# A change to a kernel

A Trainium2 kernel in raw Bass. Each change is traced through the code before it is run; then its result is given, and at the end why.

## The inputs

From the reference program:

~~~python
D_MODEL = 1024
BATCH = 1
SEQ = 256
DEPTH = 2
MLSTM_HEADS = 4
MLSTM_QK_DIM = 128
MLSTM_V_DIM = 256
MLSTM_CHUNK = 64
CONV_K = 4
SB_HEADS = 16
SB_HEAD_DIM = D_MODEL // SB_HEADS
Q_BLOCK = 128
N_EXPERTS = 64
TOP_K = 8
N_GROUPS = 8
TOPK_GROUPS = 4
EXPERT_FF = 128
SHARED_FF = 256
ROUTED_SCALE = 2.5
EPS = 1e-6
MLSTM_QK = MLSTM_HEADS * MLSTM_QK_DIM
MLSTM_V = MLSTM_HEADS * MLSTM_V_DIM
SB_WIDTH = SB_HEADS * SB_HEAD_DIM
IN_WIDTH = 2 * MLSTM_QK + 2 * MLSTM_V + 2 * MLSTM_HEADS + 3 * SB_WIDTH + 2 * D_MODEL
kernel_name = 'hybrid_mlstm_stickbreak_moe'
_drawn_inputs = setup_inputs
def setup_inputs(seed: int = 0) -> dict:
    key = jax.random.key(seed)
    ks = jax.random.split(key, 24)
    nrm = lambda k, shape, sc: jax.random.normal(k, shape, jnp.float32) * sc
    E, F, FS = N_EXPERTS, EXPERT_FF, SHARED_FF
    return {
        'x': nrm(ks[0], (BATCH, SEQ, D_MODEL), 1.0),
        'c': nrm(ks[1], (BATCH, D_MODEL), 1.0),
        'ada_w': nrm(ks[2], (DEPTH, D_MODEL, 6 * D_MODEL), 0.5 * D_MODEL ** -0.5),
        'ada_b': nrm(ks[3], (DEPTH, 6 * D_MODEL), 0.02),
        'norm1_w': 1.0 + nrm(ks[4], (DEPTH, D_MODEL), 0.05),
        'w_in': nrm(ks[5], (DEPTH, D_MODEL, IN_WIDTH), D_MODEL ** -0.5),
        'conv_w': nrm(ks[6], (DEPTH, CONV_K, 2 * MLSTM_QK), CONV_K ** -0.5),
        'conv_b': nrm(ks[7], (DEPTH, 2 * MLSTM_QK), 0.02),
        'm_igate_b': nrm(ks[8], (DEPTH, MLSTM_HEADS), 0.1),
        'm_fgate_b': 3.0 + nrm(ks[9], (DEPTH, MLSTM_HEADS), 0.5),
        'm_norm_w': 1.0 + nrm(ks[10], (DEPTH, MLSTM_V), 0.05),
        'w_proj_a': nrm(ks[11], (DEPTH, MLSTM_V, D_MODEL), MLSTM_V ** -0.5),
        'w_proj_b': nrm(ks[12], (DEPTH, SB_WIDTH, D_MODEL), SB_WIDTH ** -0.5),
        'w_out': nrm(ks[13], (DEPTH, D_MODEL, D_MODEL), D_MODEL ** -0.5),
        'norm2_w': 1.0 + nrm(ks[14], (DEPTH, D_MODEL), 0.05),
        'router_w': nrm(ks[15], (DEPTH, D_MODEL, E), D_MODEL ** -0.5),
        'router_b': nrm(ks[16], (DEPTH, E), 0.01),
        'w_gate': nrm(ks[17], (DEPTH, E, D_MODEL, F), D_MODEL ** -0.5),
        'w_up': nrm(ks[18], (DEPTH, E, D_MODEL, F), D_MODEL ** -0.5),
        'w_down': nrm(ks[19], (DEPTH, E, F, D_MODEL), F ** -0.5),
        'sh_gate': nrm(ks[20], (DEPTH, D_MODEL, FS), D_MODEL ** -0.5),
        'sh_up': nrm(ks[21], (DEPTH, D_MODEL, FS), D_MODEL ** -0.5),
        'sh_down': nrm(ks[22], (DEPTH, FS, D_MODEL), FS ** -0.5),
        'final_norm_w': 1.0 + nrm(ks[23], (D_MODEL,), 0.05),
    }
def setup_inputs(seed=0):
    import zlib
    import numpy as np
    out = dict(_drawn_inputs(seed))
    spreads = {}
    factors = {'conv_b': 4.56, 'm_igate_b': 64.0}
    for name, (base, spread) in spreads.items():
        noise = np.random.default_rng([zlib.crc32(name.encode()), seed]).standard_normal(out[name].shape)
        drawn = base * np.exp(spread * noise) if base else spread * noise
        out[name] = __import__('jax').numpy.asarray(drawn.astype(out[name].dtype))
    for name, factor in factors.items():
        out[name] = (out[name] * factor).astype(out[name].dtype)
    return out
~~~

## The kernel

This version passes the check below. Parts that the changes do not touch are left out, as marked.

~~~python
from contextlib import ExitStack
import concourse.bass as bass
from concourse import mybir
F32 = mybir.dt.float32
F32R = mybir.dt.float32r
ALU = mybir.AluOpType
ACT = mybir.ActivationFunctionType
AX = mybir.AxisListType
P = 128
EPS = 1e-6
ROUTED_SCALE = 2.5
TOP_K, TOPK_GROUPS, N_GROUPS = 8, 4, 8
RING = 4
AHEAD = RING - 1
MASKED = -1e30
FAR = 3e38
# ... lines 17 to 23 stand in the diff
def hold(eng, sem):
    eng.sem_inc(sem, 1)
class Steps:
    def __init__(self, eng, sem, per_layer):
        self.eng, self.sem, self.per_layer = eng, sem, per_layer
        self.base, self.k = 0, 0
    def at(self, base):
        self.base, self.k = base, 0
# ... lines 32 to 36 left out
    def link(self, ins):
        self.count(ins)
        self.wait_for(self.k)
def trunk(nc, x, c, ada_w, ada_b, norm1_w, w_in, conv_w, conv_b, m_igate_b, m_fgate_b, m_norm_w,
          w_proj_a, w_proj_b, w_out, norm2_w, router_w, router_b, w_gate, w_up, w_down,
          sh_gate, sh_up, sh_down, final_norm_w, gates_dram, out):
    _, T, D = x.shape
    L = ada_w.shape[0]
    TB, KB = T // P, D // P
    E, FF = w_gate.shape[1], w_gate.shape[3]
    H = m_igate_b.shape[1]
    QK = conv_w.shape[2] // (2 * H)
    V = w_proj_a.shape[1] // H
    DH = 64
    NPAIR = D // (2 * DH)
# ... lines 52 to 55 left out
    EG = E // N_GROUPS
    CAUSAL = T + P
    PAIRS_IT, SB_U = 4, 16
    SBQ = [1, 4, 8, 12]
    ML_U = 8
    PJ_U = 4
# ... lines 62 to 65 left out
    g_out = g_pj + KB // 2 * PJ_U // RING
    g_moe = g_out + 3
    g_post = g_moe + E * 3 // RING
    GL = g_post + 1
    NVAL = NPAIR // 2 + H
    with ExitStack() as ctx:
        def sb(name, shape, dt=F32):
            return ctx.enter_context(nc.sbuf_tensor(name, shape, dt))
        def sem(name):
            return ctx.enter_context(nc.semaphore(name))
        PS = ctx.enter_context(nc.psum_tensor("PS", [P, 8, 512], F32))
# ... lines 77 to 81 left out
        x_sb = sb("x_sb", [P, TB, D])
        h_hi = sb("h_hi", [P, KB, T], F32R)
        h_lo = sb("h_lo", [P, KB, T], F32R)
        hm_hi = sb("hm_hi", [P, KB, T], F32R)
        hm_lo = sb("hm_lo", [P, KB, T], F32R)
        hs_hi = sb("hs_hi", [P, KB, T], F32R)
# ... lines 88 to 94 stand in the diff
        h_full = gb_sb[:, 0:4, :].rearrange("p (a b) t -> p a (b t)", a=2)
        zt = sb("zt", [P, 2, CAUSAL])
        sp = sb("sp", [P, 2, CAUSAL])
        sp_hi = sb("sp_hi", [P, 2, CAUSAL], F32R)
        sp_lo = sb("sp_lo", [P, 2, CAUSAL], F32R)
# ... lines 100 to 105 stand in the diff
        v_hi = sb("v_hi", [P, TB, VA], F32R)
        v_lo = sb("v_lo", [P, TB, VA], F32R)
        sv_hi = sb("sv_hi", [P, TB, 2 * P], F32R)
        sv_lo = sb("sv_lo", [P, TB, 2 * P], F32R)
        qk_pad = sb("qk_pad", [P, 2, NT - 1 + T])
        conv = sb("conv", [P, 2, T])
        sig = sb("sig", [P, 2, T])
        mo_sb = sb("mo_sb", [P, 2, T])
# ... lines 114 to 116 left out
        ident = sb("ident", [P, P])
        ident_r = sb("ident_r", [P, P], F32R)
        ones = sb("ones", [P, P])
        negmask = sb("negmask", [P, P], F32R)
        negtri = sb("negtri", [P, P], F32R)
        negones = sb("negones", [P, P], F32R)
# ... lines 123 to 126 left out
        NROW = NT * KB + 2 * KB
        par_rows = sb("par_rows", [NROW, P])
        par = sb("par", [P, NROW])
# ... lines 130 to 135 left out
        st = sb("st", [P, 8, 2])
        rb = sb("rb", [P, E])
        sc = sb("sc", [P, TB, E])
        sel = sb("sel", [P, TB, E])
        rep = sb("rep", [P, TB, E])
        gts = sb("gts", [P, TB, E])
        m8 = sb("m8", [P, TB, N_GROUPS, 8])
        gp = sb("gp", [P, TB, 16])
# ... lines 144 to 150 stand in the diff
        r_i, r_f, r_b, r_m, r_t, r_e = rows
        w_s0, w_s1 = M_sb, att[:].rearrange("p a b -> p (a b)")[:, 0:H * P].rearrange("p (h t) -> p h t", h=H)
        S_f, S_hi, S_lo = sp[:, 0, :], sp_hi[:, 0, :], sp_lo[:, 0, :]
# ... lines 154 to 170 left out
        adan_used = sem("adan_used")
# ... lines 172 to 178 stand in the diff
        h_ready = sem("h_ready")
# ... lines 180 to 189 left out
        g_ready = sem("g_ready")
        qkhi_ready = sem("qkhi_ready")
        qk_ready = sem("qk_ready")
        vhi_ready = sem("vhi_ready")
        v_ready = sem("v_ready")
        z_done = sem("z_done")
        ln_ready = sem("ln_ready")
# ... lines 197 to 200 left out
        att_ready = sem("att_ready")
# ... lines 202 to 226 left out
        sg_ready = sem("sg_ready")
# ... lines 228 to 235 stand in the diff
        gT_stored = sem("gT_stored")
# ... lines 237 to 243 left out
        dve_step = sem("dve_step")
        pool_held, pe_held, dve_held = sem("pool_held"), sem("pe_held"), sem("dve_held")
# ... lines 246 to 253 stand in the diff
            def load(src, g, i, width=1024):
# ... lines 255 to 327 left out
        def _(pool):
# ... lines 329 to 385 left out
            with pool.Fori(0, L) as l:
# ... lines 387 to 401 left out
                load_small(g1_sb[:], ada_b[ds(l), 2 * D:3 * D].to_broadcast([P, D]))
                load_small(rb[:], router_b[ds(l), :].to_broadcast([P, E]))
                assert len(small) == N_SMALL
                pool.wait_ge(mix_added, l * 8 + 4)
                hold(pool, pool_held)
                pool.dma_start(g2_sb[:], ada_b[ds(l), 5 * D:6 * D].to_broadcast([P, D])).then_inc(g2_loaded, 16)
                conditioning(l, 1)
                pool.wait_ge(w_ready, l * (2 * H) + 2 * H)
                hold(pool, pool_held)
# ... lines 411 to 414 left out
                pool.wait_ge(gT_ready, l * 1 + 1)
                hold(pool, pool_held)
                pool.dma_start(gates_dram, gT).then_inc(gT_stored, 16)
# ... lines 418 to 452 left out
        def _(act):
            act.wait_ge(c_loaded, 16)
            nc.scalar.activation(c_sb[:, 1, :], c_sb[:, 0, :], ACT.Sigmoid).then_inc(sig_ready, 1)
            def split(g, i, width=1024):
                act.wait_ge(unit_used, g * RING + i + 1)
                act.wait_ge(raw_loaded[i % RING], (g + i // RING + 1) * 16)
                nc.scalar.activation(w_hi[:, i % RING, 0:width], raw[:, i % RING, 0:width], ACT.Copy
# ... lines 460 to 483 stand in the diff
                act.wait_ge(row_v, l * 3 + 3)
                nc.scalar.activation(r_t, r_t, ACT.Exp, scale=-1.0).then_inc(row_a, 1)
# ... lines 486 to 488 left out
                nc.scalar.activation(r_e, r_e, ACT.Exp, scale=-1.0).then_inc(row_a, 1)
                with act.Fori(0, NPAIR // PAIRS_IT) as it:
                    gi = g + g_sb + it * (SB_U // RING)
# ... lines 492 to 499 stand in the diff
                        act.wait_ge(av_done, n + 1)
                        for a in range(2):
                            q = slice(a * DH, (a + 1) * DH)
                            nc.scalar.activation(hs_hi[q, ds(jj), :],
                                                 PS[q, 3:4, a * T:(a + 1) * T], ACT.Copy).then_inc(hshi_ready, 1)
                    def ga_part(i, jj, bank=2):
                        split(gi, i + AHEAD)
                        used(gi, i)
                        nc.scalar.activation(ga_sb[:, ds(jj), :], PS[:, bank:bank + 1, 0:T], ACT.Copy).then_inc(g_evac, 1)
                    for j in range(PAIRS_IT):
                        n, u = pr + j, SBQ[j]
                        split(gi, u + AHEAD)
                        split(gi, u + 1 + AHEAD)
                        used(gi, u + 1)
                        nc.scalar.activation(qk_hi[:, 0, :], PS[:, 0, 0:T], ACT.Copy, scale=DH ** -0.5
                                             ).then_inc(qkhi_ready, 1)
                        nc.scalar.activation(qk_hi[:, 1, :], PS[:, 0, T:2 * T], ACT.Copy).then_inc(qkhi_ready, 1)
                        if j:
                            par2 = (j - 1) % 2
                            att_part(n - 1)
                        split(gi, u + 2 + AHEAD)
                        if j % 2:
                            used(gi, u + 2)
# ... lines 523 to 529 stand in the diff
                        act.wait_ge(ln_ready, n * 3 + 2)
                        nc.scalar.activation(zt[:], zt[:], ACT.Ln, bias=1.0).then_inc(ln_ready, 1)
# ... lines 532 to 534 left out
                    par2 = (PAIRS_IT - 1) % 2
# ... lines 536 to 543 left out
                for h in range(H):
                    nc.scalar.activation(w_s1[:, h, :], M_sb[:, h, P:T], ACT.Exp, bias=ucol[:, 1, h:h + 1],
                                         scale=-1.0).then_inc(w_ready, 1)
# ... lines 547 to 585 left out
                with act.Fori(0, KB // 2) as it:
                    gi = g + g_pj + it * (PJ_U // RING)
                    for b in range(2):
# ... lines 589 to 591 left out
                        nc.scalar.activation(sig[:, 0, :], ga_sb[:, ds(it * 2 + b), :].rearrange("p a t -> p (a t)"),
                                             ACT.Sigmoid).then_inc(sg_ready, 1)
                        nc.scalar.activation(sig[:, 1, :], gb_sb[:, ds(it * 2 + b), :].rearrange("p a t -> p (a t)"),
                                             ACT.Sigmoid).then_inc(sg_ready, 1)
                        split(gi, 2 * b + 2 + AHEAD)
                        act.wait_ge(yf_ready, n + 3)
                        nc.scalar.activation(h_hi[:, ds(it * 2 + b), :], y1.rearrange("p (a t) -> p a t", a=1),
# ... lines 599 to 609 stand in the diff
                    used(gi, i)
                    nc.scalar.activation(sig[:, par, :], PS[:, 6 + par, 0:T], ACT.Silu).then_inc(silu_ready, 1)
                    act.wait_ge(hid_full, n + 4)
                    nc.scalar.activation(hid_hi[:, par, :], conv[:, par, :], ACT.Copy).then_inc(hidhi_ready, 1)
                split(g + g_out, 11 + AHEAD)
                hidden(l * EV, 1, g + g_out, 11)
                with act.Fori(0, E // EXP_IT) as it:
                    gi = g + g_moe + it * 3
                    for e in range(EXP_IT):
                        split(gi, 3 * e + AHEAD)
                        split(gi, 3 * e + 1 + AHEAD)
                        hidden(l * EV + it * EXP_IT + (e + 1), e % 2, gi, 3 * e + 1)
# ... lines 622 to 629 stand in the diff
            link = steps.link
# ... lines 631 to 633 left out
            dve.sem_inc(yf_ready, 2)
            dve.sem_inc(hm_ready, 1)
            dve.sem_inc(y_ready, 1)
            dve.sem_inc(hid_full, 3)
            dve.wait_ge(x_loaded, 16)
            dve.sem_inc(mix_added, 4)
            dve.wait_ge(sig_ready, 1)
            v.tensor_tensor(cond[:], c_sb[:, 0, :], c_sb[:, 1, :], ALU.mult).then_inc(row_v, 1)
# ... lines 642 to 650 left out
            def split(g, i, width=1024):
                dve.wait_ge(hi_ready, g * RING + i + 1)
                s = i % RING
                v.tensor_tensor(w_lo[:, s, 0:width], raw[:, s, 0:width], w_hi[:, s, 0:width].bitcast(F32),
                                ALU.subtract).then_inc(lo_ready, 1)
            def used(g, i):
                dve.wait_ge(unit_used, g * RING + (i + 1 + RING))
            def rsqrt(a, y, t):
                link(v.tensor_scalar(y.bitcast(mybir.dt.int32), a.bitcast(mybir.dt.int32), -0.5, 1597463007.0,
                                     ALU.mult, ALU.add))
                for i in range(3):
                    link(v.scalar_tensor_tensor(t, y, -0.5, y, ALU.mult, ALU.mult))
# ... lines 663 to 676 stand in the diff
                        dve.wait_ge(h_ready, n * 4 + (b - 1))
# ... lines 678 to 697 left out
            with dve.Fori(0, L) as l:
# ... lines 699 to 728 left out
                with dve.Fori(0, NPAIR // PAIRS_IT) as it:
                    gi = g + g_sb + it * (SB_U // RING)
                    pr = l * NPAIR + it * PAIRS_IT
                    def att_part(n):
                        dve.wait_ge(atthi_ready, n + 1)
                        v.tensor_tensor(att_lo[:], att[:], att_hi[:].bitcast(F32), ALU.subtract).then_inc(attlo_ready, 1)
# ... lines 735 to 741 left out
                    for j in range(PAIRS_IT):
                        n, u = pr + j, SBQ[j]
                        split(gi, u + AHEAD)
                        split(gi, u + 1 + AHEAD)
                        dve.wait_ge(qkhi_ready, l * (2 * NPAIR + H) + (it * (2 * PAIRS_IT) + 2 * j) + 2)
                        v.scalar_tensor_tensor(qk_lo[:, 0, :], PS[:, 0, 0:T], DH ** -0.5, qk_hi[:, 0, :].bitcast(F32),
                                               ALU.mult, ALU.subtract)
                        v.tensor_tensor(qk_lo[:, 1, :], PS[:, 0, T:2 * T], qk_hi[:, 1, :].bitcast(F32),
                                        ALU.subtract).then_inc(qk_ready, 1)
                        if j:
                            att_part(n - 1)
                        split(gi, u + 2 + AHEAD)
                        if j % 2:
                            dve.wait_ge(vhi_ready, l * NVAL + it * (PAIRS_IT // 2) + (j // 2 + 1))
                            v.tensor_tensor(sv_lo[:].rearrange("p a b -> p (a b)"), PS[:, 1, :],
# ... lines 757 to 763 stand in the diff
                        dve.wait_ge(sphi_ready, n + 1)
                        v.tensor_tensor(sp_lo[:], sp[:], sp_hi[:].bitcast(F32), ALU.subtract).then_inc(splo_ready, 1)
# ... lines 766 to 783 left out
                with dve.Fori(0, H) as it:
# ... lines 785 to 808 left out
                    dve.wait_ge(sig_ready, n + 2)
                    link(v.scalar_tensor_tensor(conv[:, 0, :], conv[:, 0, :], QK ** -0.5, sig[:, 0, :],
                                                ALU.mult, ALU.mult))
                    v.tensor_tensor(conv[:, 1, :], conv[:, 1, :], sig[:, 1, :], ALU.mult).then_inc(qkf_ready, 1)
                    dve.wait_ge(qkhi_ready, l * (2 * NPAIR + H) + it + (2 * NPAIR + 1))
                    v.tensor_tensor(qk_lo[:], conv[:], qk_hi[:].bitcast(F32), ALU.subtract).then_inc(qk_ready, 1)
                    dve.wait_ge(vhi_ready, l * NVAL + it + (NPAIR // 2 + 1))
                    v.tensor_tensor(v_lo[:, :, 0:V], PS[:, 1, :].rearrange("p (a v) -> p a v", v=V),
                                    v_hi[:, :, 0:V].bitcast(F32), ALU.subtract).then_inc(v_ready, 1)
# ... lines 818 to 863 left out
                with dve.Fori(0, KB // 2) as it:
                    gi = g + g_pj + it * (PJ_U // RING)
                    steps.at(l * ND + n_ada + it * 4)
                    for b in range(2):
# ... lines 868 to 875 left out
                        v.tensor_tensor(y1, y1, y2, ALU.add).then_inc(yf_ready, 1)
                        dve.wait_ge(yhi_ready, n + 1)
                        v.tensor_tensor(h_lo[:, ds(it * 2 + b), :], y1.rearrange("p (a t) -> p a t", a=1),
                                        h_hi[:, ds(it * 2 + b), :].bitcast(F32), ALU.subtract).then_inc(y_ready, 1)
                n_pj = n_ada + KB // 2 * 4
                steps.at(l * ND + n_pj)
# ... lines 882 to 903 stand in the diff
                    for q in range(N_GROUPS):
                        ins = v.max(m8[:, t, q, :], sel[:, t, q * EG:(q + 1) * EG])
# ... lines 906 to 917 left out
# ... lines 918 to 929 stand in the diff
                link(ins)
                hold(dve, dve_held)
# ... lines 932 to 942 left out
                def hidden(n, par, gate):
                    dve.wait_ge(silu_ready, n + 1)
                    ins = v.tensor_tensor(conv[:, par, :], sig[:, par, :], PS[:, 6 + par, T:2 * T], ALU.mult)
                    if gate is not None:
                        link(ins)
                        ins = v.tensor_tensor(conv[:, par, :], conv[:, par, :], gate_b[:, gate, :], ALU.mult)
                    ins.then_inc(hid_full, 1)
# ... lines 950 to 959 stand in the diff
                    steps.at(l * ND + n_moe + it * EXP_IT)
                    for e in range(EXP_IT):
                        split(gi, 3 * e + AHEAD)
                        split(gi, 3 * e + 1 + AHEAD)
                        if e % 2 == 0:
                            dve.wait_ge(gate_loaded[e // 2], (l * (E // EXP_IT) + it + 1) * 16)
                        hidden(l * EV + it * EXP_IT + (e + 1), e % 2, e)
                        split(gi, 3 * e + 2 + AHEAD)
                n_post = n_moe + E
# ... lines 969 to 977 stand in the diff
                                              h_full[:, h, :], ALU.add)
                        ins.then_inc(mix_added, 1)
                        dve.wait_ge(mix_added, l * 8 + (9 + 2 * t + h))
# ... lines 981 to 984 left out
            dve.wait_ge(par_loaded, (L * N_SMALL + 1) * 16)
# ... lines 986 to 990 left out
        def _(pe):
            mm = nc.tensor.matmul
            pe.sem_inc(unit_used, RING)
            pe.wait_ge(consts, N_CONST)
            def three(out, a, b, start, stop, check=False):
# ... lines 996 to 1001 stand in the diff
                return [w[:, s, 0:nk * n].rearrange("p (k n) -> p k n", n=n) for w in (w_hi, w_lo)]
            def feat_major(g, i, out, rhs=None):
                w = unit(g, i, P)
                rh, rl = rhs or (h_hi, h_lo)
                for k in range(KB):
                    ins = three(out, (w[0][:, k, :], w[1][:, k, :]), (rh[:, k, :], rl[:, k, :]), k == 0, k == KB - 1)
                ins.then_inc(unit_used, 1)
            def token_major(g, i, q):
                w = unit(g, i, V, 4)
                for t in range(TB):
                    for k in range(4):
                        kk = 4 * q + k
                        ins = three(PS[:, 1, t * V:(t + 1) * V],
                                    (h_hi[:, kk, t * P:(t + 1) * P], h_lo[:, kk, t * P:(t + 1) * P]),
                                    (w[0][:, k, :], w[1][:, k, :]), kk == 0 and t == 0, kk == KB - 1)
# ... lines 1017 to 1026 stand in the diff
                for k in range(KB):
                    ins = mm(PS[:, bank, out_col + k:out_col + k + 1], ada_acc[:, off + k:off + D:KB], ones[:, 0:1],
# ... lines 1029 to 1035 left out
            with pe.Fori(0, L) as l:
# ... lines 1037 to 1045 left out
                for a in range(2):
                    for k in range(KB):
                        if a == 0 and k % 2 == 0:
                            pe.wait_ge(h_ready, l * 8 + (k // 2 + 1))
# ... lines 1050 to 1053 left out
                with pe.Fori(0, NPAIR // PAIRS_IT) as it:
                    gi = g + g_sb + it * (SB_U // RING)
# ... lines 1056 to 1092 stand in the diff
                        feat_major(gi, u, PS[:, 0, 0:T])
                        feat_major(gi, u + 1, PS[:, 0, T:2 * T])
# ... lines 1095 to 1119 left out
                with pe.Fori(0, H) as it:
# ... lines 1121 to 1125 left out
                    token_major(gi, 3, 0)
# ... lines 1127 to 1136 stand in the diff
                    pe.wait_ge(s_ready, n + 2)
                    pe.wait_ge(g_ready, l * 2 + 1)
                    for t in range(TB):
                        for s in range(t + 1):
                            col = t * P if s == 0 else T
# ... lines 1142 to 1164 left out
                for i in range(8):
# ... lines 1166 to 1168 left out
                    for t in range(TB):
                        bank = (6 if i < 4 else 0) + t
                        for k in range(2):
# ... lines 1172 to 1187 stand in the diff
                    feat_major(g, i + 1, PS[:, 6 + par, T:2 * T])
                def down(g, i, n, par, stop=False):
                    w = unit(g, i, 512, 2)
                    pe.wait_ge(hid_ready, n + 1)
                    for t in range(TB):
                        for h in range(2):
# ... lines 1194 to 1216 stand in the diff
        "w_proj_a", "w_proj_b", "w_out", "norm2_w", "router_w", "router_b", "w_gate", "w_up", "w_down",
# ... lines 1218 to 1235 left out
~~~

## The check

Each version is built for the chip and then run in the instruction-level simulator with its race detector on. The run must end, and the outputs must be finite and agree with the reference within bounds. A version can fail by a data race, a semaphore race, a deadlock, NaN or inf, wrong values, a read of memory that it has not written, or a refusal by the build. The simulator fills memory that was never written with NaN and refuses most reads of bytes that still belong to an earlier tile.

## Change 1, to the kernel above

~~~diff
--- before.py
+++ after.py
@@ -17,7 +17,7 @@
 N_SMALL = 11
 N_CONST = 17
 N_HEAD = 22
-STEPS = 227
+STEPS = 230
 LEXP = "natural_log_exp_and_others"
 def ds(i, n=1):
     return bass.ds(i, n)
@@ -88,7 +88,7 @@
         hs_lo = sb("hs_lo", [P, KB, T], F32R)
         ga_sb = sb("ga_sb", [P, KB, T])
         gb_sb = sb("gb_sb", [P, KB, T])
-        xn = ga_sb[:].rearrange("p a b -> p (a b)").rearrange("p (t d) -> p t d", t=TB)
+        squares = ga_sb[:].rearrange("p a b -> p (a b)").rearrange("p (t d) -> p t d", t=TB)
         g1_sb = sb("g1_sb", [P, D])
         g2_sb = sb("g2_sb", [P, D])
         ada0_raw = [ada_raw[:, 0, :], ada_raw[:, 1, :], gb_sb[:].rearrange("p a b -> p (a b)")]
@@ -100,6 +100,8 @@
         att = sb("att", [P, 2, CAUSAL])
         att_hi = sb("att_hi", [P, 2, CAUSAL], F32R)
         att_lo = sb("att_lo", [P, 2, CAUSAL], F32R)
+        ztf, spf, spf_hi, spf_lo, attf, attf_hi, attf_lo = [w[:].rearrange("p a b -> p (a b)") for w in (
+            zt, sp, sp_hi, sp_lo, att, att_hi, att_lo)]
         qk_hi = sb("qk_hi", [P, 2, T], F32R)
         qk_lo = sb("qk_lo", [P, 2, T], F32R)
         VA = V + 2
@@ -144,7 +146,8 @@
         gr = sb("gr", [P, TB, 16])
         t8 = sb("t8", [P, TB, 8])
         gm = sb("gm", [P, 2, TB, N_GROUPS])
-        gT = mo_sb[0:E, 0, :]
+        gT, scT = mo_sb[0:E, 0, :], mo_sb[0:E, 1, :]
+        diag = sig[:, :, 0:P]
         row_keep = [conv[0:H, 0, :], conv[0:H, 1, :], mo_sb[0:H, 1, :]]
         rows = [sp[0:H, 0, 0:T], att[0:H, 0, 0:T], sp[0:H, 1, 0:T], att[0:H, 1, 0:T],
                 zt[0:H, 0, 0:T], zt[0:H, 1, 0:T]]
@@ -172,7 +175,7 @@
         g2_loaded = sem("g2_loaded")
         consts = sem("consts")
         ss_done = sem("ss_done")
-        xn_ready = sem("xn_ready")
+        diag_ready = sem("diag_ready")
         tr_done = sem("tr_done")
         hf_ready = sem("hf_ready")
         hhi_ready = sem("hhi_ready")
@@ -228,8 +231,10 @@
         yf_ready = sem("yf_ready")
         yhi_ready = sem("yhi_ready")
         y_ready = sem("y_ready")
+        bank_done = sem("bank_done")
         mix_added = sem("mix_added")
         rt_ready = sem("rt_ready")
+        sc_turned = sem("sc_turned")
         gts_ready = sem("gts_ready")
         gt_done = sem("gt_done")
         gT_ready = sem("gT_ready")
@@ -246,8 +251,10 @@
         EV = E + 2
         ND = STEPS
         block = ctx.enter_context(nc.Block())
-        def dram_rows(w, l):
-            return w[ds(l)].rearrange("o a b -> (o a) b")
+        BY_ROWS = [(0, 0), (0, 1), (1, 0), (1, 1)]
+        BY_HALVES = [(0, 0), (1, 0), (0, 1), (1, 1)]
+        def scores_bank(par):
+            return PS[:, 4 + 2 * par:6 + 2 * par, :].rearrange("p a b -> p (a b)")[:, 0:2 * CAUSAL]
         @block.sync
         def _(sp_e):
             sp_e.dma_start(x_sb[:], x.rearrange("o (t p) d -> p (o t) d", p=P)).then_inc(x_loaded, 16)
@@ -460,24 +467,23 @@
                                      ).then_inc(hi_ready, 1)
             def used(g, i):
                 act.wait_ge(unit_used, g * RING + (i + 1 + RING))
-            def norm_in(n, whole=None):
-                for t in range(TB):
-                    if whole:
-                        act.wait_ge(mix_added, whole[t])
-                    nc.scalar.activation(xn[:, t, :], x_sb[:, t, :], ACT.Square,
-                                         accum_out=st[:, 0, t:t + 1]).then_inc(ss_done, 1)
+            def norm_in(order, whole):
+                for t, h in order:
+                    act.wait_ge(mix_added, whole)
+                    whole = whole + 1
+                    nc.scalar.activation(squares[:, t, h * 512:(h + 1) * 512], x_sb[:, t, h * 512:(h + 1) * 512],
+                                         ACT.Square, accum_out=st[:, h, t:t + 1]).then_inc(ss_done, 1)
             def norm_hi(n):
                 for b in range(4):
                     act.wait_ge(hf_ready, n * 4 + (b + 1))
                     nc.scalar.activation(h_hi[:, 2 * b:2 * b + 2, :], h_full[:, b % 2, :].rearrange(
                         "p (k t) -> p k t", t=T), ACT.Copy).then_inc(hhi_ready, 1)
-            act.wait_ge(mix_added, 4)
             with act.Fori(0, L) as l:
                 g = l * GL
                 split(g, 0, 2 * H * KB)
                 split(g, 1)
                 split(g, 2)
-                norm_in(l * 2, [l * 8 + 2, l * 8 + 4])
+                norm_in(BY_ROWS, l * 8 + 1)
                 norm_hi(l * 2)
                 split(g, 3)
                 nc.scalar.preload_act_table_set(LEXP)
@@ -492,8 +498,7 @@
                     pr = l * NPAIR + it * PAIRS_IT
                     def att_part(n):
                         act.wait_ge(l_done, n + 1)
-                        zb = PS[:, 4 + 2 * par2:6 + 2 * par2, 0:CAUSAL]
-                        nc.scalar.activation(att[:], zb, ACT.Exp).then_inc(att_ready, 1)
+                        nc.scalar.activation(attf, scores_bank(par2), ACT.Exp).then_inc(att_ready, 1)
                         act.wait_ge(att_ready, n + 1)
                         nc.scalar.activation(att_hi[:], att[:], ACT.Copy).then_inc(atthi_ready, 1)
                     def av_part(n, jj):
@@ -523,7 +528,7 @@
                             nc.scalar.activation(sv_hi[:].rearrange("p a b -> p (a b)"), PS[:, 1, :], ACT.Copy
                                                  ).then_inc(vhi_ready, 1)
                         act.wait_ge(z_done, n + 1)
-                        nc.scalar.activation(zt[:], PS[:, 4 + 2 * (j % 2):6 + 2 * (j % 2), 0:CAUSAL], ACT.Abs
+                        nc.scalar.activation(ztf, scores_bank(j % 2), ACT.Abs
                                              ).then_inc(ln_ready, 1)
                         act.wait_ge(ln_ready, n * 3 + 1)
                         nc.scalar.activation(zt[:], zt[:], ACT.Exp, scale=-1.0).then_inc(ln_ready, 1)
@@ -599,11 +604,11 @@
                                              ACT.Copy).then_inc(yhi_ready, 1)
                 for i in range(8):
                     split(g + g_out, i + 1 + AHEAD, E * KB if i + 1 + AHEAD == 9 else 1024)
+                norm_in(BY_HALVES, l * 8 + 5)
                 split(g + g_out, 9 + AHEAD)
-                norm_in(l * 2 + 1, [l * 8 + 7, l * 8 + 8])
                 norm_hi(l * 2 + 1)
                 used(g + g_out, 9)
-                nc.scalar.activation(sc[:], PS[:, 4, 0:TB * E].rearrange("p (t e) -> p t e", e=E), ACT.Sigmoid
+                nc.scalar.activation(scT, PS[0:E, 4, 0:T], ACT.Sigmoid
                                      ).then_inc(rt_ready, 1)
                 split(g + g_out, 10 + AHEAD)
                 def hidden(n, par, gi, i):
@@ -622,8 +627,7 @@
                         split(gi, 3 * e + 2 + AHEAD)
                 split(g + g_post, AHEAD)
                 hidden(l * EV + (E + 1), 0, g + g_post, 1)
-            act.wait_ge(mix_added, L * 8 + 4)
-            norm_in(L * 2)
+            norm_in(BY_ROWS, L * 8 + 1)
         @block.vector
         def _(dve):
             steps = Steps(dve, dve_step, ND)
@@ -663,14 +667,15 @@
                     link(v.tensor_tensor(t, t, a, ALU.mult))
                     link(v.scalar_tensor_tensor(a if i == 2 else y, t, 1.5, y, ALU.add, ALU.mult))
             def rstd(n):
-                dve.wait_ge(ss_done, n * 2 + 2)
-                link(v.tensor_scalar(st[:, 1, :], st[:, 0, :], 1.0 / D, EPS, ALU.mult, ALU.add))
+                dve.wait_ge(ss_done, n * 4 + 4)
+                link(v.tensor_tensor(st[:, 1, :], st[:, 0, :], st[:, 1, :], ALU.add))
+                link(v.tensor_scalar(st[:, 1, :], st[:, 1, :], 1.0 / D, EPS, ALU.mult, ALU.add))
                 rsqrt(st[:, 1, :], st[:, 7, :], st[:, 6, :])
             def norm(n):
                 rstd(n)
                 for t in range(TB):
-                    v.tensor_scalar(xn[:, t, :], x_sb[:, t, :], st[:, 1, t:t + 1], None, ALU.mult
-                                    ).then_inc(xn_ready, 1)
+                    v.tensor_scalar(diag[:, t, :], ident[:], st[:, 1, t:t + 1], None, ALU.mult
+                                    ).then_inc(diag_ready, 1)
             def modulated(n, which):
                 def full(b):
                     if b >= 2:
@@ -757,7 +762,7 @@
                                             sv_hi[:].rearrange("p a b -> p (a b)").bitcast(F32),
                                             ALU.subtract).then_inc(v_ready, 1)
                         dve.wait_ge(ln_ready, n * 3 + 3)
-                        v.scalar_tensor_tensor(sp[:], PS[:, 4 + 2 * (j % 2):6 + 2 * (j % 2), 0:CAUSAL], 0.0, zt[:],
+                        v.scalar_tensor_tensor(spf, scores_bank(j % 2), 0.0, ztf,
                                                ALU.max, ALU.add).then_inc(sp_ready, 1)
                         dve.wait_ge(sp_ready, n + 1)
                         v.tensor_copy(sp_hi[:], sp[:]).then_inc(sphi_ready, 1)
@@ -882,22 +887,26 @@
                 for i in range(8):
                     split(g + g_out, i + 1 + AHEAD, E * KB if i + 1 + AHEAD == 9 else 1024)
                     if i % 4 == 3:
-                        used(g + g_out, i + 1)
                         h = i // 4
                         for t in range(TB):
+                            if t == 0:
+                                dve.wait_ge(bank_done, l * 5 + (h + 1))
+                            else:
+                                used(g + g_out, i + 1)
                             bank = (6 if h == 0 else 0) + t
                             link(v.tensor_tensor(h_full[:, t, :], PS[:, bank, :], g1_sb[:, h * 512:(h + 1) * 512],
                                                  ALU.mult))
                             v.tensor_tensor(x_sb[:, t, h * 512:(h + 1) * 512], x_sb[:, t, h * 512:(h + 1) * 512],
                                             h_full[:, t, :], ALU.add).then_inc(mix_added, 1)
                             dve.wait_ge(mix_added, l * 8 + (5 + 2 * h + t))
+                norm(l * 2 + 1)
                 split(g + g_out, 9 + AHEAD)
-                norm(l * 2 + 1)
                 modulated(l * 2 + 1, 1)
                 split(g + g_out, 10 + AHEAD)
-                dve.wait_ge(rt_ready, l * 1 + 1)
+                dve.wait_ge(sc_turned, l * 1 + 1)
+                v.tensor_copy(sc[:].rearrange("p t e -> p (t e)"), PS[:, 5, 0:TB * E])
                 for t in range(TB):
-                    ins = v.tensor_tensor(sel[:, t, :], sc[:, t, :], rb[:], ALU.add)
+                    ins = v.tensor_tensor(sel[:, t, :], PS[:, 5, t * E:(t + 1) * E], rb[:], ALU.add)
                 link(ins)
                 hold(dve, dve_held)
                 for t in range(TB):
@@ -918,12 +927,12 @@
                 link(ins)
                 link(v.tensor_tensor(gm[:, 0, :, :], gr[:, :, 0:N_GROUPS], gp[:, :, 0:N_GROUPS], ALU.not_equal))
                 link(v.tensor_scalar(gm[:, 1, :, :], gm[:, 0, :, :], -1.0, -MASKED, ALU.add, ALU.mult))
-                for t in range(TB):
-                    for q in range(N_GROUPS):
-                        e = slice(q * EG, (q + 1) * EG)
-                        ins = v.tensor_scalar(sel[:, t, e], sel[:, t, e], gm[:, 0, t, q:q + 1], gm[:, 1, t, q:q + 1],
-                                              ALU.mult, ALU.add)
-                link(ins)
+                by_group = sel[:].rearrange("p t (q e) -> p (t q) e", e=EG)
+                def each(i):
+                    return gm[:, i, :, :].rearrange("p t (q o) -> p (t q) o", o=1).to_broadcast([P, TB * N_GROUPS, EG])
+                link(v.tensor_tensor(by_group, by_group, each(0), ALU.mult))
+                link(v.tensor_tensor(by_group, by_group, each(1), ALU.add))
+                split(g + g_out, 11 + AHEAD)
                 hold(dve, dve_held)
                 for t in range(TB):
                     ins = v.max(t8[:, t, :], sel[:, t, :])
@@ -950,10 +959,9 @@
                     dve.wait_ge(hidhi_ready, n + 1)
                     v.tensor_tensor(hid_lo[:, par, :], conv[:, par, :], hid_hi[:, par, :].bitcast(F32),
                                     ALU.subtract).then_inc(hid_ready, 1)
-                split(g + g_out, 11 + AHEAD)
                 hidden(l * EV, 1, None)
                 dve.wait_ge(gt_done, l * 1 + 1)
-                v.tensor_copy(gT, PS[0:E, 5, 0:T]).then_inc(gT_ready, 1)
+                v.tensor_copy(gT, PS[0:E, 4, 0:T]).then_inc(gT_ready, 1)
                 n_moe = n_pj + steps.k
                 with dve.Fori(0, E // EXP_IT) as it:
                     gi = g + g_moe + it * 3
@@ -969,9 +977,12 @@
                 steps.at(l * ND + n_post)
                 split(g + g_post, AHEAD)
                 hidden(l * EV + (E + 1), 0, None)
-                used(g + g_post, 3)
                 for t in range(TB):
                     for h in range(2):
+                        if 2 * t + h < 3:
+                            dve.wait_ge(bank_done, l * 5 + (2 * t + h + 3))
+                        else:
+                            used(g + g_post, 3)
                         link(v.tensor_tensor(h_full[:, h, :], PS[:, 2 * t + h, :], g2_sb[:, h * 512:(h + 1) * 512],
                                              ALU.mult))
                         ins = v.tensor_tensor(x_sb[:, t, h * 512:(h + 1) * 512], x_sb[:, t, h * 512:(h + 1) * 512],
@@ -996,6 +1007,10 @@
                 mm(out, a[0], b[0], start=start, stop=False, skip_group_check=True)
                 mm(out, a[0], b[1], start=False, stop=False, skip_group_check=True)
                 return mm(out, a[1], b[0], start=False, stop=stop, skip_group_check=True)
+            def two(w):
+                return w.rearrange("p (a t) -> p a t", a=2)
+            def twice(w):
+                return w.to_broadcast([w.shape[0], 2, w.shape[2]])
             def unit(g, i, n, nk=KB):
                 pe.wait_ge(lo_ready, g * RING + (i + 1 + RING))
                 s = i % RING
@@ -1017,10 +1032,11 @@
                 ins.then_inc(unit_used, 1)
             def turn(n):
                 for t in range(TB):
-                    pe.wait_ge(xn_ready, n * 2 + (t + 1))
+                    pe.wait_ge(diag_ready, n * 2 + (t + 1))
                     for k in range(KB):
                         col = (k % 2) * T + t * P
-                        ins = nc.tensor.transpose(PS[:, k // 2, col:col + P], xn[:, t, k:D:KB], ident[:])
+                        ins = mm(PS[:, k // 2, col:col + P], x_sb[:, t, k:D:KB], diag[:, t, :], start=True, stop=True,
+                                 skip_group_check=True)
                         if t == 1 and k % 2:
                             ins.then_inc(tr_done, 1)
             def ones_cols(off, out_col, bank):
@@ -1056,37 +1072,35 @@
                     pr = l * NPAIR + it * PAIRS_IT
                     def scores(n, j):
                         pe.wait_ge(qk_ready, l * (NPAIR + H) + (it * PAIRS_IT + j) + 1)
+                        o0, o1 = PS[:, 4 + 2 * (j % 2), :], PS[:, 5 + 2 * (j % 2), :]
                         for a in range(2):
                             q = slice(a * DH, (a + 1) * DH)
-                            bank = 4 + 2 * (j % 2) + a
-                            for s in range(TB):
-                                o = PS[:, bank, s * T:s * T + T - s * P]
-                                three(o, (qk_hi[q, 1, s * P:(s + 1) * P], qk_lo[q, 1, s * P:(s + 1) * P]),
-                                      (qk_hi[q, 0, s * P:T], qk_lo[q, 0, s * P:T]), s == 0, False)
-                                ins = mm(PS[:, bank, s * T:s * T + P], ident_r[:], negmask[:], start=False, stop=False,
-                                         skip_group_check=True)
+                            three(o0[:, a * T:(a + 1) * T], (qk_hi[q, 1, 0:P], qk_lo[q, 1, 0:P]),
+                                  (qk_hi[q, 0, :], qk_lo[q, 0, :]), a == 0, False)
+                            three(two(o1)[:, :, a * P:(a + 1) * P], (qk_hi[q, 1, P:T], qk_lo[q, 1, P:T]),
+                                  (twice(qk_hi[q, 0:1, P:T]), twice(qk_lo[q, 0:1, P:T])), a == 0, False)
+                        for o in (two(o0)[:, :, 0:P], two(o1[:, 0:T])):
+                            ins = mm(o, ident_r[:], twice(negmask[:].rearrange("p (a t) -> p a t", a=1)), start=False,
+                                     stop=False, skip_group_check=True)
                         ins.then_inc(z_done, 1)
                     def sums(n, j):
                         pe.wait_ge(splo_ready, n + 1)
-                        for a in range(2):
-                            bank = 4 + 2 * (j % 2) + a
-                            for w in (sp_hi, sp_lo):
-                                mm(PS[:, bank, 0:T], negtri[:], w[:, a, 0:T], start=False, stop=False, skip_group_check=True)
-                                mm(PS[:, bank, T:CAUSAL], negtri[:], w[:, a, T:CAUSAL], start=False, stop=False,
-                                   skip_group_check=True)
-                                ins = mm(PS[:, bank, P:T], negones[:], w[:, a, T:CAUSAL], start=False, stop=w is sp_lo,
-                                         skip_group_check=True)
+                        o0, o1 = PS[:, 4 + 2 * (j % 2), :], PS[:, 5 + 2 * (j % 2), :]
+                        for w in (spf_hi, spf_lo):
+                            mm(o0, negtri[:], w[:, 0:2 * T], start=False, stop=False, skip_group_check=True)
+                            mm(two(o0)[:, :, P:T], negones[:], two(w[:, 2 * T:2 * CAUSAL]), start=False,
+                               stop=w is spf_lo, skip_group_check=True)
+                            ins = mm(o1[:, 0:T], negtri[:], w[:, 2 * T:2 * CAUSAL], start=False, stop=w is spf_lo,
+                                     skip_group_check=True)
                         ins.then_inc(l_done, 1)
                     def values(n, j):
                         pe.wait_ge(v_ready, l * NVAL + it * (PAIRS_IT // 2) + (j // 2 + 1))
                         pe.wait_ge(attlo_ready, n + 1)
                         f = slice(j % 2 * P, (j % 2 + 1) * P)
-                        for a in range(2):
-                            o = PS[:, 3, a * T:(a + 1) * T]
-                            three(o, (sv_hi[:, 0, f], sv_lo[:, 0, f]),
-                                  (att_hi[:, a, 0:T], att_lo[:, a, 0:T]), True, False)
-                            ins = three(o[:, P:T], (sv_hi[:, 1, f], sv_lo[:, 1, f]),
-                                        (att_hi[:, a, T:CAUSAL], att_lo[:, a, T:CAUSAL]), False, True)
+                        o = PS[:, 3, :]
+                        three(o, (sv_hi[:, 0, f], sv_lo[:, 0, f]), (attf_hi[:, 0:2 * T], attf_lo[:, 0:2 * T]), True, False)
+                        ins = three(two(o)[:, :, P:T], (sv_hi[:, 1, f], sv_lo[:, 1, f]),
+                                    (two(attf_hi[:, 2 * T:2 * CAUSAL]), two(attf_lo[:, 2 * T:2 * CAUSAL])), False, True)
                         ins.then_inc(av_done, 1)
                     for j in range(PAIRS_IT):
                         n, u = pr + j, SBQ[j]
@@ -1127,10 +1141,10 @@
                     token_major(gi, 4, 1)
                     feat_major(gi, 5, PS[:, 2, 0:T])
                     pe.wait_ge(qk_ready, l * (NPAIR + H) + it + (NPAIR + 1))
-                    for s in range(TB):
-                        b = slice(s * P, (s + 1) * P)
-                        ins = three(PS[:, 3, s * T:s * T + T - s * P], (qk_hi[:, 1, b], qk_lo[:, 1, b]),
-                                    (qk_hi[:, 0, s * P:T], qk_lo[:, 0, s * P:T]), True, True)
+                    three(PS[:, 3, 0:T], (qk_hi[:, 1, 0:P], qk_lo[:, 1, 0:P]), (qk_hi[:, 0, :], qk_lo[:, 0, :]),
+                          True, False)
+                    ins = three(two(PS[:, 3, T:2 * T]), (qk_hi[:, 1, P:T], qk_lo[:, 1, P:T]),
+                                (twice(qk_hi[:, 0:1, P:T]), twice(qk_lo[:, 0:1, P:T])), False, True)
                     ins.then_inc(s_done, 1)
                     feat_major(gi, 6, PS[:, 2, T:2 * T])
                     pe.wait_ge(v_ready, l * NVAL + it + (NPAIR // 2 + 1))
@@ -1172,16 +1186,16 @@
                             kk = 2 * q + k
                             ins = three(PS[:, bank, :], (h_hi[:, kk, t * P:(t + 1) * P], h_lo[:, kk, t * P:(t + 1) * P]),
                                         (w[0][:, k, :], w[1][:, k, :]), kk == 0, kk == KB - 1)
+                        if q == 3 and t == 0:
+                            ins.then_inc(bank_done, 1)
                     ins.then_inc(unit_used, 1)
                 turn(l * 2 + 1)
                 w = unit(g + g_out, 9, E)
-                for t in range(TB):
-                    for k in range(KB):
-                        if t == 0 and k % 2 == 0:
-                            pe.wait_ge(h_ready, l * 8 + (k // 2 + 5))
-                        ins = three(PS[:, 4, t * E:(t + 1) * E],
-                                    (h_hi[:, k, t * P:(t + 1) * P], h_lo[:, k, t * P:(t + 1) * P]),
-                                    (w[0][:, k, :], w[1][:, k, :]), k == 0, k == KB - 1)
+                for k in range(KB):
+                    if k % 2 == 0:
+                        pe.wait_ge(h_ready, l * 8 + (k // 2 + 5))
+                    ins = three(PS[0:E, 4, 0:T], (w[0][:, k, :], w[1][:, k, :]), (h_hi[:, k, :], h_lo[:, k, :]),
+                                k == 0, k == KB - 1)
                 ins.then_inc(unit_used, 1)
                 def hidden(g, i, par):
                     feat_major(g, i, PS[:, 6 + par, 0:T])
@@ -1194,23 +1208,31 @@
                             ins = three(PS[:, 2 * t + h, :],
                                         (hid_hi[:, par, t * P:(t + 1) * P], hid_lo[:, par, t * P:(t + 1) * P]),
                                         (w[0][:, h, :], w[1][:, h, :]), False, stop)
+                            if stop and 2 * t + h < 3:
+                                ins.then_inc(bank_done, 1)
                     ins.then_inc(unit_used, 1)
                     return ins
-                hidden(g + g_out, 10, 1)
+                feat_major(g + g_out, 10, PS[:, 7, 0:T])
+                pe.wait_ge(rt_ready, l * 1 + 1)
+                hold(pe, pe_held)
+                for t in range(TB):
+                    ins = nc.tensor.transpose(PS[:, 5, t * E:(t + 1) * E], scT[:, t * P:(t + 1) * P], ident[0:E, 0:E])
+                ins.then_inc(sc_turned, 1)
+                feat_major(g + g_out, 11, PS[:, 7, T:2 * T])
+                hidden(g + g_moe, 0, 0)
                 for b in range(4):
                     mm(PS[:, b, :], zeros_r[:], h_hi[:, 0:2, :].rearrange("p a b -> p (a b)"), start=True, stop=False,
                        skip_group_check=True)
                 pe.wait_ge(gts_ready, l * 1 + 1)
                 hold(pe, pe_held)
                 for t in range(TB):
-                    ins = nc.tensor.transpose(PS[0:E, 5, t * P:(t + 1) * P], gts[:, t, :], ident[:])
+                    ins = nc.tensor.transpose(PS[0:E, 4, t * P:(t + 1) * P], gts[:, t, :], ident[:])
                 ins.then_inc(gt_done, 1)
                 with pe.Fori(0, E // EXP_IT) as it:
                     gi = g + g_moe + it * 3
                     for e in range(EXP_IT):
-                        hidden(gi, 3 * e, e % 2)
                         down(gi, 3 * e + 2, l * EV + it * EXP_IT + e, 1 - e % 2)
-                hidden(g + g_post, 0, 0)
+                        hidden(gi, 3 * e + 3, 1 - e % 2)
                 down(g + g_post, 2, l * EV + E, 1)
                 down(g + g_post, 3, l * EV + (E + 1), 0, True)
 _INS = ["x", "c", "ada_w", "ada_b", "norm1_w", "w_in", "conv_w", "conv_b", "m_igate_b", "m_fgate_b", "m_norm_w",
~~~

### Trace

1. Inventory in diff order.
   - `STEPS` goes 227 to 230.
   - `xn` becomes `squares` (in `ga_sb`). Flat views `ztf` to `attf_lo` are added. `scT` is `mo_sb[0:E,1,:]` and `diag` is `sig[:,:,0:P]`.
   - Semaphores: `diag_ready` replaces `xn_ready`; `bank_done` and `sc_turned` are new.
   - `dram_rows` goes; `BY_ROWS`, `BY_HALVES`, `scores_bank` arrive.
   - ACT: `norm_in` runs by halves into `st[:,0:2,:]`; Exp/Abs read flat scores; the router sigmoid writes `scT`.
   - DVE: `rstd` adds the halves, `norm` writes `diag`, evacuation goes bank by bank, `sc` and `sel` read bank 5, group masking is broadcast, split 11+AHEAD moves, gT comes from bank 4.
   - PE: `turn` multiplies by `diag`; scores/sums/values/mLSTM scores are relaid; the router is transposed; the expert loop is rotated.

2. Do the step counts fit 230? `rstd` gains one link, twice a layer: +2. Group masking had one link and now has two: +1. 227+3=230. The final `rstd` is outside the layer loop. `n_ada` is set in omitted lines; `n_moe = n_pj + steps.k` follows the count itself.

3. `norm_in` against `mix_added`. Layer 0 waits 1,2,3,4, met by the initial `sem_inc(mix_added, 4)` after `x_loaded`. Mix increments run h outer, t inner: 5=(t0,h0), 6=(t1,h0), 7=(t0,h1), 8=(t1,h1). `BY_HALVES` lists exactly those. Post increments 9..12 run t outer, and `BY_ROWS` at l=1 waits 9..12. The last norm starts at L*8+1=17. `ss_done` rises 4 per norm, matching `n * 4 + 4`. `rstd` overwrites `st[:,1,:]`, and ACT rewrites it only after a later DVE `mix_added`.

4. Who owns `sig` while `diag` lives there? DVE writes it after its own reads of the old sigmoid/silu values, with linked steps between, and ACT's writes were waited for through `silu_ready` or `sg_ready`. After `turn`, ACT's next write in layer phase two follows `used(g_out, 11)`, which PE signals after `turn`. The sigmoids of phase one come after `hf_ready`, hence after `tr_done`. Closed.

5. `turn`: `x_sb[:, t, k:D:KB]` is [128 tokens, 128 features] and `diag` is [128,128], so the product is the transposed, scaled x. Each group is one matmul with `start=True`; later starts in the bank clear bits, not data. The operands are fp32. DVE wrote `x_sb` before its wait on `mix_added` and its `diag_ready`; for the first `turn` SP loads `x_sb` and DVE waits for `x_loaded`.

6. Score layout. `scores_bank(0)` is columns 0:768 over banks 4 and 5. Bank 4 holds key block 0: head 0 at 0:256, head 1 at 256:512. Bank 5 holds key block 1: head 0 at 0:128, head 1 at 128:256.
   - `two(o1)[:, :, a*P:(a+1)*P]` writes columns 0:128 and 256:384 for a=0, and 128:256 and 384:512 for a=1; the upper copies lie beyond 768 and are unread.
   - Only a=0 starts, so a=1 finds clear bits and overwrites.
   - The mask covers 0:128 and 256:384 of bank 4, and 0:256 of bank 5: the four diagonal blocks.

7. Do the two heads conflict in one bank? Head 0 reads partitions 0:64 and head 1 reads 64:128: different row tiles. They formerly wrote different banks and now share `o0` and `o1`. The Trainium skill's PSUM page says two TensorE writes from different row tiles into one bank and quadrant at once collide. Issue order is three into o0 (tile 0), three into o1 (tile 0), three into o0 (tile 1), three into o1 (tile 1). At the tile change the neighbours are o1 from tile 0 and o0 from tile 1, different banks. Before the second o1 set come three 256-column matmuls on tile 1. The skill's TensorE page gives matmuls that start and end in program order with about 4 ns between tiles, so same-bank writes are separated by whole streams. No overlap follows, though no semaphore states it; some risk remains.

8. `sums`: `negtri` over 0:512 of `spf` hits bank 4; `negones` adds key block 1 (512:640, 640:768) to columns 128:256 and 384:512, the later queries of each head; `negtri` on 512:768 hits bank 5 0:256. `values` uses the same split in bank 3: head a stays at `a*T`, where ACT evacuates it. All three agree.

9. mLSTM scores: `PS[:,3,0:T]` starts; the second write puts key block 1 at 256:384 and a copy at 384:512 with start False on cleared bits. Values at the old offsets are unchanged.

10. `bank_done`: per layer PE gives 2 (q==3, t==0) and 3 (stop, 2t+h = 0,1,2), five in all. DVE waits l*5+1, +2, then +3,+4,+5; the second or last bank uses `unit_used`. While DVE reads bank 6, PE writes bank 7; likewise 0 against 1. The semaphore sits on the last matmul of that bank, so its sum is complete.

11. Router: stationary w [128,64], moving h [128,256] gives `PS[0:E,4,0:T]`. ACT waits `used(9)`, writes `scT`, increments `rt_ready`; PE waits for it and transposes [64,128] with `ident[0:E,0:E]` to [128,64] in bank 5. DVE waits `sc_turned` and reads bank 5. PE next writes bank 4 (gates) after `rt_ready`, so ACT's read is over; DVE reads bank 4 after `gt_done`. `mo_sb` as `scT` has no later reader this layer; `gT` is the other row.

12. Ring order after rotation. PE uses units 9,10,11, then 12,13 before waiting `gts_ready`. DVE gives lo 12 after `norm` and 13 after `modulated`, both before gates. DVE's moved split 14 needs hi 14, which needs unit 10 used; PE uses 10 before its `rt_ready` wait. ACT reaches split 14 after split 13 (unit 9 used). No cycle.

13. Expert loop. e=0: `down` n=0 par 1, then hidden unit 3 par 1; bank 7 is free because `down` waited `hid_ready` 1, which follows DVE's PSUM reads. e=1: down n=1 par 0, hidden par 0. The last e is odd, so hidden 3e+3 is g_post unit 0, par 0, and the post downs use units 2 and 3. `zeros_r` clears banks 0..3 after `h_ready`, before any down.

14. Group masking: `sel` as [P,16,8], `gm` broadcast over 8, multiply linked, then add linked. The same arithmetic holds, -1e30 for dropped groups. Each operand is in SBUF and legal for VectorE.

15. Omitted lines could still name `xn` or `dram_rows`; nothing printed does. Weighing: waits, banks and counts all balance. The riskiest new access is head 1's write into the bank head 0 wrote from another row tile; the interleaving o0, o1, o0, o1 with in-order matmuls closes it. The forecast is a pass.

Verdict before the run: it passes the check (chance of passing: 80 in 100).

### Result

The version failed with a data race.

~~~text
RaceCondition: Single-core race (core 0)
READ(ident) without proper synchronization with prior op WRITE(ident) which is Pool instruction #9, but this READ is only synchronized with Pool instructions through #4.
Prior Instruction I-700 :  PL TensorScalarAffineSelect out=[dt.float32@ident_set:[[128, 128], [1, 128]]] in=[R[Pool_val_1065353216_701], dt.float32@ident_set:[[128, 128], [1, 128]]] base=0 pattern=[[-1, 128]] channel_multiplier=1 compare_op=AluOpType.not_equal fill_value=nan  update:S[consts]++1
Current Instruction I-2022 : DVE TensorScalarPtr wait:S[dve_step]>=R[DVE_tmp_2019] out=[dt.float32@sig_set:[[512, 128], [1, 128]]] in=[dt.float32@ident_set:[[128, 128], [1, 128]], dt.float32@st_set+2:[[16, 128], [1, 1]]] op0=AluOpType.mult reverse0=False op1=AluOpType.bypass reverse1=False apply_transpose=False is_tensor_scalar_addr=False is_scalar_tensor_tensor=False is_tensor_tensor_scan=False negate_second_output=False  update:S[diag_ready]++1
~~~

## Trying a fix

The message says that a DVE read of `ident` (I-2022, which writes `sig_set` and raises `diag_ready`) needs Pool instruction #9, I-700, which writes `ident` and raises `consts`. The reader is synchronised with Pool only through #4. Its own wait is on `dve_step`, which says nothing of Pool. Change 1 set this off: `norm` used to multiply `x_sb` by `st`, and now multiplies `ident[:]` into `diag`. PE has `pe.wait_ge(consts, N_CONST)` for its reads; no printed DVE line waits there. The repair makes DVE wait for the full `consts` count before the first `diag` write. Inside `norm` that covers both calls. An earlier place could block DVE work that Pool's setup needs, likely in left-out lines. No other printed DVE line reads `ident`.

~~~diff
--- before.py
+++ after.py
@@ -674,4 +674,5 @@
             def norm(n):
                 rstd(n)
+                dve.wait_ge(consts, N_CONST)
                 for t in range(TB):
                     v.tensor_scalar(diag[:, t, :], ident[:], st[:, 1, t:t + 1], None, ALU.mult
~~~

I-700 raises `consts`, so the full count orders it before both `diag` writes. PE already needs the same 17 before `turn`, and `modulated` needs `tr_done` from `turn`, so the wait adds no new cycle unless setup depends on `diag`. No linked step is added, so `STEPS` stays 230. The remaining risk is a later fault that the early race hid, in the relaid scores, the router or the rotated expert loop. Chance of passing: 77 in 100.

The patched version failed with a data race.

~~~text
PsumBankConflict: PSUM bank conflict (core 0): PE WRITE(PS) and the earlier PE WRITE(PS) both use PSUM bank 4, partitions 0-31, and nothing orders them: the earlier instruction is PE instruction #156 and engine PE is only synchronized with PE instructions through #129. PSUM collision: two Tensor Engine matmuls from different row tiles (stationary operands at SBUF partitions 0 and 64, tiling mode 64x128) write the same PSUM bank quadrant (partitions 0-127 and 0-127) without ordering. The PE array runs different row tiles of one tiling mode concurrently; on trn2 this is NRT error 1004 (PSUM_COLLISION) at 4 or more fp32 columns per matmul and silently wrong sums at 1-2 columns. Order the two with a semaphore wait, or put them on different banks. (neuron-cc's scheduler fences such pairs, in a pass concourse does not run; Tile serializes the accesses to each PSUM bank.)
[cut]
~~~

### A second try, on top of the first

The first try held: the `ident` message is gone, and a fault it hid now shows. PE writes bank 4 from row tile 64 while PE #156 from row tile 0 has written it, synchronised only through #129. In `scores`, change 1 sends both heads into `o0` (bank 4 for even `j`) and both into `o1`. Keys at partitions 0:64 serve head 0 and 64:128 head 1; each head formerly had its own bank. The interleaving of o0 and o1, on which step 7 relied, is no wait. It is enough that PE sees head 0's last matmul complete before head 1's first. One semaphore between the heads serves `o0` and `o1` and keeps the shared layout. The next pair's head 0 is ordered: `sums` waits for `splo_ready`, which follows `z_done`. No other printed place switches row tiles of one tiling mode in one bank without a wait between.

~~~diff
--- before.py
+++ after.py
@@ -233,4 +233,5 @@
         y_ready = sem("y_ready")
         bank_done = sem("bank_done")
+        head_done = sem("head_done")
         mix_added = sem("mix_added")
         rt_ready = sem("rt_ready")
@@ -1079,6 +1080,9 @@
                             three(o0[:, a * T:(a + 1) * T], (qk_hi[q, 1, 0:P], qk_lo[q, 1, 0:P]),
                                   (qk_hi[q, 0, :], qk_lo[q, 0, :]), a == 0, False)
-                            three(two(o1)[:, :, a * P:(a + 1) * P], (qk_hi[q, 1, P:T], qk_lo[q, 1, P:T]),
-                                  (twice(qk_hi[q, 0:1, P:T]), twice(qk_lo[q, 0:1, P:T])), a == 0, False)
+                            ins = three(two(o1)[:, :, a * P:(a + 1) * P], (qk_hi[q, 1, P:T], qk_lo[q, 1, P:T]),
+                                        (twice(qk_hi[q, 0:1, P:T]), twice(qk_lo[q, 0:1, P:T])), a == 0, False)
+                            if a == 0:
+                                ins.then_inc(head_done, 1)
+                                pe.wait_ge(head_done, l * NPAIR + (it * PAIRS_IT + j) + 1)
                         for o in (two(o0)[:, :, 0:P], two(o1[:, 0:T])):
                             ins = mm(o, ident_r[:], twice(negmask[:].rearrange("p (a t) -> p a t", a=1)), start=False,
~~~

Head 0's last matmul raises `head_done` once per pair, and its completion covers the earlier matmuls of that head. The wait counts `NPAIR` pairs a layer, so its target is the number of increments so far, and each later increment follows it in PE order. It waits only on PE's own past work, so no cycle arises. A further hidden fault in values, router or expert loop remains possible, as does an unprinted extra call of `scores`. Chance of passing: 77 in 100.

The patched version passed the check.

The run confirms that the two waits together pass. The first try's run had the first wait alone, and the `ident` message was gone; the second wait alone was not run, and the patched version was not run on a chip. The patch cures both faults and keeps the shared banks, but gives up any overlap of the two heads on PE. "The next pair's head 0 is ordered" misplaces the reuse: `4 + 2 * (j % 2)` gives neighbouring pairs different banks. Placing the first wait inside `norm` rested on a guess at left-out lines; once before the layer loop would order it too, but the printed lines do not show whether that place would close a cycle with Pool's setup.

## Why change 1 failed

Two rules decide the case. The first is the check's: a read of what another engine wrote needs a wait that covers that write. Engines run in parallel, and unsynchronised access to the same memory is a real hazard. Before the change the old `norm` did not touch `ident`, and the transposes in `turn` read it on PE, behind PE's own wait. A chip could scale an unfinished identity and give wrong values; whether Pool would in practice be late is not run.

The second is on PSUM: two TensorE writes from different row tiles of one tiling mode into one bank and quadrant must be ordered by software. The Trainium skill's PSUM page says so and gives error 1004, or silently wrong sums at 1-2 columns. Queue order does not supply that order. The old line `bank = 4 + 2 * (j % 2) + a` protected the scores, because it gave the heads different banks.

The trace in hindsight. Steps 4 and 5 missed the first fault. Step 4 asked who owns `sig` under `diag`, the destination. Step 5 said "DVE wrote `x_sb` before its wait on `mix_added` and its `diag_ready`" and did not ask who writes the other source, `ident[:]`. It was treated as a ready constant. The printed code gave no ground for that: `pe.wait_ge(consts, N_CONST)` stands near the start of the PE program, while the printed start of the VectorE program waits for `x_loaded` and `sig_ready` only.

Step 7 found the rule that decides the second fault and answered it with issue order and intervening streams, leaving some risk. Its "No overlap follows" is not a conclusion that issue order allows. Step 15 then said that the interleaving "closes it" and that the waits all balance; both are false. Issue order may make an overlap improbable, but it is not enough to order writes from different row tiles of one tiling mode into the same quadrant of one PSUM bank, and the second run refused it. The patched version puts a wait on `head_done` between the heads.

The counts in steps 2, 3 and 10 hold: 230, the `mix_added` values, and five `bank_done` per layer.

To carry over. When a change moves the use of a setup constant to another engine, check that the new read is ordered after the constant's writer, by that engine's own wait or by a chain of waits that leads to it; a wait in the former reader's program does not by itself cover it. When it moves matmuls from different row tiles of one tiling mode into the same quadrant of one PSUM bank, look for a wait or an explicit drain that orders them; issue order is not enough.
